# A change to a kernel

A Trainium2 kernel in Tile. Each change is traced through the code before it is run; then its result is given, and at the end why.

## The inputs

From the reference program:

~~~python
D_MODEL = 2048
BATCH = 1
SEQ = 128
DEPTH = 2
DEC_BATCH = 1
DEC_SEQ = 512
PAST_LEN = 128
GRID_W = 64
N_AB = (DEPTH + 1) // 2
N_C = DEPTH // 2
A_HEADS = 8
A_NOPE = 128
A_ROPE = 64
A_VDIM = 128
A_QK = A_NOPE + A_ROPE
Q_LORA = 512
KV_LORA = 256
A_WIDTH = A_HEADS * A_VDIM
B_HEADS = 8
B_DK = 128
B_DV = 128
B_KDIM = B_HEADS * B_DK
B_WIDTH = B_HEADS * B_DV
B_CHUNK = 32
C_HEADS = 16
C_KV_HEADS = 4
C_GROUP = C_HEADS // C_KV_HEADS
C_HEAD_DIM = 128
C_WIDTH = C_HEADS * C_HEAD_DIM
C_KV_WIDTH = C_KV_HEADS * C_HEAD_DIM
WINDOW = 128
C_BLOCK = 128
Q_BLOCK = 128
ROPE_BASE = 10000.0
EPS = 1e-6
NEG_BIG = -1e30
AB_SIZES = (Q_LORA, KV_LORA, A_ROPE, A_WIDTH, B_KDIM, B_KDIM, B_KDIM, B_WIDTH, B_WIDTH)
AB_IN = sum(AB_SIZES)
AB_MIX = A_WIDTH + B_WIDTH
C_SIZES = (C_WIDTH, C_KV_WIDTH, C_KV_WIDTH, C_WIDTH)
C_IN = sum(C_SIZES)
kernel_name = 'hybrid_mla_hgrn2_swa_prefix_dit_step'
_first_inputs = setup_inputs
_narrow_inputs = setup_inputs
~~~

The reference program's inputs, by name, type and shape:

~~~text
x_prompt: float32 [1, 128, 2048]
x_sample: float32 [1, 512, 2048]
cache_ckv: float32 [1, 1, 128, 256]
cache_kpe: float32 [1, 1, 128, 64]
state_hgrn_fwd: float32 [1, 1, 8, 128, 128]
state_hgrn_bwd: float32 [1, 1, 8, 128, 128]
cache_k_c: float32 [1, 1, 128, 4, 128]
cache_v_c: float32 [1, 1, 128, 4, 128]
c: float32 [1, 2048]
c_ctx: float32 [2048]
mod_w_ab: float32 [1, 2048, 6144]
mod_b_ab: float32 [1, 6144]
norm_ab: float32 [1, 2048]
w_in_ab: float32 [1, 2048, 6976]
q_lora_norm: float32 [1, 512]
kv_lora_norm: float32 [1, 256]
w_q_up: float32 [1, 512, 1536]
w_kv_up: float32 [1, 256, 2048]
q_norm_ab: float32 [1, 192]
k_norm_ab: float32 [1, 192]
hgrn_lb_logits: float32 [1, 2, 1024]
hgrn_out_norm: float32 [1, 128]
w_out_ab: float32 [1, 2048, 2048]
mod_w_c: float32 [1, 2048, 6144]
mod_b_c: float32 [1, 6144]
norm_c: float32 [1, 2048]
w_in_c: float32 [1, 2048, 5120]
q_norm_c: float32 [1, 128]
k_norm_c: float32 [1, 128]
sink_c: float32 [1, 16]
w_out_c: float32 [1, 2048, 2048]
~~~

## The kernel

This version passes the check below. Parts that the changes do not touch are left out, as marked.

~~~python
from contextlib import ExitStack, contextmanager
from itertools import chain
import concourse.bass as bass
import concourse.tile as tile
from concourse import mybir
F32 = mybir.dt.float32
F32R = mybir.dt.float32r
U8 = mybir.dt.uint8
AF = mybir.ActivationFunctionType
ALU = mybir.AluOpType
AX = mybir.AxisListType
P = 128
D = 2048
KT = 16
TS = 512
TP = 128
T = TS + TP
HALF = T // 2
EPS = 1e-6
BIG = -1e30
XMIN = -43.0
HEADS = 8
LEVELS = (8, 16, 32, 64)
class Trunk:
    def __init__(self, tc, ctx, io):
        self.tc = tc
        self.nc = tc.nc
        self.ctx = ctx
        self.io = io
        self.n = 0
    def name(self, s):
        self.n += 1
        return f"{s}_{self.n}"
    def t(self, pool, shape, dtype=F32, tag=None, bufs=None):
        kw = {} if bufs is None else {"bufs": bufs}
        return pool.tile(list(shape), dtype, tag=tag, name=self.name(tag), **kw)
    def transpose(self, out, in_):
        k = in_.shape[0]
        self.nc.tensor.transpose(out, in_, self.ident[:k, :k])
    def rsqrt(self, out, v, tmp, add):
        nc = self.nc
        nc.scalar.activation(out, v, AF.Ln, bias=self.bias_of(add, out.shape[0]))
        nc.scalar.activation(out, out, AF.Exp, scale=-0.5)
        nc.vector.tensor_tensor(tmp, out, out, op=ALU.mult)
        nc.vector.scalar_tensor_tensor(tmp, v, add, tmp, op0=ALU.add, op1=ALU.mult)
        nc.vector.tensor_scalar(tmp, tmp, scalar1=-0.5, scalar2=1.5, op0=ALU.mult, op1=ALU.add)
        nc.vector.tensor_tensor(out, out, tmp, op=ALU.mult)
    def bias_of(self, v, parts):
        if v not in self.bias_tiles:
            b = self.t(self.const, [P, 1], tag=f"bias{len(self.bias_tiles)}")
            self.nc.gpsimd.memset(b, float(v))
            self.bias_tiles[v] = b
        return self.bias_tiles[v][:parts]
    def sigmoid(self, out, x):
        nc = self.nc
        nc.scalar.activation(out, x, AF.Exp, scale=-1.0)
        nc.scalar.activation(out, out, AF.Ln, bias=self.bias_of(1.0, out.shape[0]))
        nc.scalar.activation(out, out, AF.Exp, scale=-1.0)
    def split(self, hi, lo, full):
        self.nc.scalar.activation(hi, full, AF.Copy)
        self.nc.vector.tensor_tensor(lo, full, hi.bitcast(F32), op=ALU.subtract)
    def unit(self, src, dup=False):
        nc = self.nc
        k, n = src.shape[1:]
        raw = self.t(self.rawp, [P, k, n], tag="raw")
# ... lines 66 to 73 left out
        return sp
    def three(self, out, w, a, start, stop):
        mm = self.nc.tensor.matmul
        mm(out, lhsT=w[0], rhs=a[0], start=start, stop=False)
        mm(out, lhsT=w[0], rhs=a[1], start=False, stop=False)
        mm(out, lhsT=w[1], rhs=a[0], start=False, stop=stop)
    def coltile(self, w, c0, act, n=P, us=(0, 1)):
        wv = w.rearrange("(u k p) c -> u p k c", p=P, k=8)
        pts = [self.w("acc")[:, :HALF] for _ in range(2)]
# ... lines 83 to 93 left out
    def w(self, tag="w"):
        return self.t(self.psum, [P, 512], tag=tag, bufs=self.banks[tag])
    @contextmanager
    def banked(self, **banks):
        assert sum(banks.values()) == 8
        with self.tc.tile_pool(name=self.name("psum"), bufs=1, space=bass.MemoryType.PSUM, reuse_waits="tile") as p:
            self.psum, self.banks = p, banks
            yield
    def setup(self):
        nc, io, ctx, tc = self.nc, self.io, self.ctx, self.tc
        nc.scalar.preload_act_table_set("natural_log_exp_and_others")
        self.const = ctx.enter_context(tc.tile_pool(name="const", bufs=1))
        self.rawp = ctx.enter_context(tc.tile_pool(name="rawp", bufs=4))
        self.splitp = ctx.enter_context(tc.tile_pool(name="splitp", bufs=3))
        self.act = [ctx.enter_context(tc.tile_pool(name="act0", bufs=8)), None]
        self.dram = ctx.enter_context(tc.tile_pool(name="dram", bufs=1, space=bass.MemoryType.DRAM))
        self.bias_tiles = {}
        self.stream = None
# ... lines 112 to 116 left out
        self.ones = {}
        for v in (1.0, 1 / 128, 1 / 512, 1 / 256, 1 / 192, 0.5 / 192, 1 / 2048):
            o = self.t(c, [P, P], tag=f"ones{len(self.ones)}")
            nc.gpsimd.memset(o, v)
            self.ones[v] = o
        setup = tc.tile_pool(name="setup", bufs=1, side="right", reuse_waits="tile")
        tp = setup.__enter__()
        rows1 = self.t(tp, [P, P], tag="rows")
        for r0, nme, cnt in ((0, "norm_ab", 16), (16, "norm_c", 16), (32, "mod_b_ab", 48), (80, "mod_b_c", 48)):
# ... lines 126 to 132 left out
        for r0, nme in ((38, "q_norm_ab"), (40, "k_norm_ab")):
# ... lines 134 to 142 left out
        ps = self.w()
# ... lines 144 to 149 left out
        self.gq_n, self.gq_r, self.gk_n, self.gk_r = (cv[:, i:i + 1] for i in (38, 39, 40, 41))
# ... lines 151 to 163 left out
        mx = self.t(tp, [P, 16], tag="lbm")
# ... lines 165 to 170 left out
        nc.vector.tensor_tensor(pe, lg, mx, op=ALU.subtract)
        nc.scalar.activation(pe, pe, AF.Exp)
        nc.vector.reciprocal(mx, pe)
        nc.vector.tensor_tensor(pe, pe, mx, op=ALU.mult)
# ... lines 175 to 211 left out
    def pump(self):
        if self.stream is not None:
            next(self.stream, None)
    def modulate(self, l, k, xn):
        nc = self.nc
        for c, (s0, s1) in enumerate(((0, TS), (TS, T))):
            nc.vector.tensor_scalar(xn[:, s0:s1], xn[:, s0:s1], scalar1=self.mod[l + "a"][:, k, c:c + 1],
                                    scalar2=self.mod[l][:, k, c:c + 1], op0=ALU.mult, op1=ALU.add)
        a = self.t(self.act[k // 8], [P, 2, T], F32R, tag="act")
        self.split(a[:, 0], a[:, 1], xn)
        return a
    def start(self):
        nc, tc, io = self.nc, self.tc, self.io
        self.xT = self.t(self.dram, [D, T], tag="xT")
        self.lat = self.t(self.dram, [7 * P, T], tag="lat")
        with tc.tile_pool(name="start", bufs=1, side="right", reuse_waits="tile") as sp:
# ... lines 228 to 243 left out
            R = self.t(sp, [P, T], tag="R")
# ... lines 245 to 252 left out
            W = io["w_in_ab"][0].rearrange("(k p) c -> p k c", p=P)
# ... lines 254 to 293 left out
    def hgrn_setup(self, pool):
        nc, io = self.nc, self.io
        self.masks = self.t(pool, [P, 6, P], U8, tag="masks")
        stage = self.t(pool, [P, 6, P], tag="e")
        nc.sync.dma_start(stage, io["k_masks"])
        nc.vector.tensor_copy(self.masks, stage)
        self.reset = self.t(pool, [P, T], tag="reset")
        nc.gpsimd.memset(self.reset, 1.0)
        nc.gpsimd.memset(self.reset.rearrange("p (b m) -> p b m", m=8)[:, :, 0:1], 0.0)
    CH = ((0, 3), (3, 5))
    def evict_silu(self, pool, pts, tag):
        nc = self.nc
        x = self.t(pool, [P, T], tag=tag)
        s = self.t(self.gatep, [P, T], tag="sil")
        for i, p in enumerate(pts):
            nc.vector.tensor_scalar(x[:, HALF * i:HALF * i + HALF], p, scalar1=XMIN, scalar2=None, op0=ALU.max)
        self.sigmoid(s, x)
        nc.vector.tensor_tensor(x, x, s, op=ALU.mult)
        return x
    def hgrn_head(self, h, pool):
        nc, io, W = self.nc, self.io, self.io["w_in_ab"][0]
# ... lines 315 to 325 left out
        for c0, c1 in self.CH:
# ... lines 327 to 330 left out
        L = t([P, 2, T], "L")
        lf = t([P, 2, T], "lf")
        nc.scalar.activation(L, e, AF.Ln, bias=self.bias_of(1.0, P))
# ... lines 334 to 337 left out
        nc.scalar.activation(L, L, AF.Exp, scale=-1.0)
# ... lines 339 to 341 left out
        K = e
# ... lines 343 to 346 left out
        NB = T // 8
        def at(flat, first, dstep):
            a = flat[:, first:first + 8 * NB]
            return bass.AP(a.tensor, a.offset, [list(a.ap[0]), [dstep, 2], [8, NB]])
        cen = at(bf, 3, T + 1)
        tot = at(bf, 7, T - 7)
        E = t([P, 2, 2, NB], "E")
        TT = t([P, 3, NB], "TT")
# ... lines 355 to 361 left out
        Q = lf
        nc.scalar.activation(Q[:, ::-1], b, AF.Exp)
        nc.vector.tensor_tensor(Q, Q, q.unsqueeze(1).to_broadcast([P, 2, T]), op=ALU.mult)
        nc.scalar.activation(b, b, AF.Exp, scale=-1.0)
        nc.vector.tensor_tensor(K, K, b, op=ALU.mult)
        PS = t([P, 5, P], "PS")
# ... lines 368 to 370 left out
        def select(dst, mi, mm):
            for c0, c1 in self.CH:
                p = self.w()
                for c in range(c0, c1):
                    mm(p[:, P * (c - c0):P * (c - c0) + P], c)
                nc.vector.copy_predicated(dst[:, c0:c1], self.masks[:, mi].unsqueeze(1).to_broadcast([P, c1 - c0, P]),
                                          p[:, :P * (c1 - c0)].rearrange("p (c d) -> p c d", d=P))
# ... lines 378 to 388 left out
        for li, m in enumerate(LEVELS):
            nb = T // (2 * m)
            def pairs(flat, c):
                a = flat[:, P * c:P * c + 1]
                return bass.AP(a.tensor, a.offset, [list(a.ap[0]), [2 * m, P // (2 * m)], [T + m, 2], [1, m]])
            def part(flat):
                a = flat[:, 0:1]
                return bass.AP(a.tensor, a.offset, [list(a.ap[0]), [T + m, 2], [2 * m, nb], [1, m]])
# ... lines 397 to 403 left out
            def neighbour(slot):
                a = tf[:, slot * NB + 1:slot * NB + 2]
                return bass.AP(a.tensor, a.offset, [list(a.ap[0]), [NB - 1, 2], [2, nb], [0, m]])
# ... lines 407 to 411 left out
            TT = nt
# ... lines 413 to 420 left out
        S = t([P, 2, 4, P], "S")
        for d, (nme, first) in enumerate((("state_hgrn_fwd", 0), ("state_hgrn_bwd", 3))):
            nc.sync.dma_start(S[:, d, first], io[nme][0, 0, h])
        for d, order in ((0, (0, 1, 2)), (1, (3, 2, 1))):
# ... lines 425 to 435 left out
        for c0, c1 in self.CH:
# ... lines 437 to 444 left out
        gate = self.evict_silu(pool, self.coltile(W, col(5952), self.h), "gate")
        nc.vector.tensor_scalar(gate, gate, scalar1=self.hg, scalar2=None, op0=ALU.mult)
        mix = t([P, T], "mix")
# ... lines 448 to 456 left out
        return mix
    def rope(self, x, table, sw):
        nc = self.nc
        nc.vector.tensor_tensor(sw, sw, table[:, 1], op=ALU.mult)
        nc.vector.tensor_tensor(x, x, table[:, 0], op=ALU.mult)
        nc.vector.tensor_tensor(x, x, sw, op=ALU.add)
    def swap(self, out, x, half):
        for i in range(0, P, 2 * half):
            self.nc.sync.dma_start(out[i:i + half], x[i + half:i + 2 * half])
            self.nc.sync.dma_start(out[i + half:i + 2 * half], x[i:i + half])
    def attn_gate(self, h):
        x = self.evict_silu(self.gatep, self.coltile(self.io["w_in_ab"][0], 832 + P * h, self.h), "lat")
        self.nc.sync.dma_start(self.gates[P * h:P * h + P], x)
    def mla_setup(self, pool, tp):
        nc, io = self.nc, self.io
# ... lines 472 to 475 left out
        def latent(j0, n, gain, tag):
# ... lines 477 to 487 left out
            R = u([P, T], "latR")
# ... lines 489 to 496 left out
        self.ckv = t([P, 2, 2, 6 * P], "ckv", F32R)
# ... lines 498 to 525 left out
        self.kss = t([P, 6 * P], "kss")
        sq = t([P, 6 * P], "ksq")
# ... lines 528 to 534 left out
        sw = t([P, TS], "sw")
        self.swap(sw, kp[:, P:5 * P], 32)
        self.rope(kp[:, P:5 * P], self.tabA, sw)
        self.kr = t([P, 2, 6 * P], "kr", F32R)
        self.split(self.kr[:, 0], self.kr[:, 1], kp)
        ql = latent(0, 4, self.q_lora_g, "ql")
        self.ql = []
        for j in range(4):
            a = t([P, 2, T], "qlh", F32R, bufs=4)
            self.split(a[:, 0], a[:, 1], ql[j])
            self.ql.append(a)
    def mla_pair(self, j, pool, pair, left):
        nc, io = self.nc, self.io
        t = lambda shape, tag, dt=F32, **k: self.t(pool, shape, dt, tag=tag, **k)
        u = lambda shape, tag, dt=F32, **k: self.t(pair, shape, dt, tag=tag, **k)
        l = lambda shape, tag, dt=F32, **k: self.t(left, shape, dt, tag=tag, **k)
        HS = [slice(HALF * i, HALF * i + HALF) for i in range(2)]
        wq = io["w_q_up"][0].rearrange("(k p) c -> p k c", p=P)
        wk = io["w_kv_up"][0].rearrange("(k p) c -> p k c", p=P)
        rawq = self.t(self.rawp, [P, 2, 4, P], tag="raw")
        for i in range(2):
            c0 = 192 * (2 * j + i)
            nc.sync.dma_start(rawq[:, i], wq[:, :, c0:c0 + P])
        spq = self.t(self.splitp, [P, 2, 2, 4, P], F32R, tag="split")
        self.split(spq[:, 0], spq[:, 1], rawq)
        rawr = self.t(self.rawp, [P, 4, P], tag="raw")
        for i in range(2):
            c0 = 192 * (2 * j + i) + P
            nc.sync.dma_start(rawr[:, :, 64 * i:64 * i + 64], wq[:, :, c0:c0 + 64])
        spr = self.t(self.splitp, [P, 2, 4, P], F32R, tag="split")
        self.split(spr[:, 0], spr[:, 1], rawr)
        rawk = self.t(self.rawp, [P, 2, 512], tag="raw")
        nc.sync.dma_start(rawk, wk[:, :, 512 * j:512 * j + 512])
        spk = self.t(self.splitp, [P, 2, 2, 512], F32R, tag="split")
        self.split(spk[:, 0], spk[:, 1], rawk)
        def up(ws, n, post):
            for i in range(2):
                p = self.w()[:, :HALF]
                for k in range(4):
                    self.three(p, (ws[0][:, k], ws[1][:, k]), (self.ql[k][:, 0, HS[i]], self.ql[k][:, 1, HS[i]]),
                               start=k == 0, stop=k == 3)
                post(p, HS[i])
        qr = u([P, T], "qr")
        sqr = u([P, T], "sqr")
        def post_r(p, s):
            nc.scalar.activation(sqr[:, s], p, AF.Square)
            nc.vector.tensor_scalar(qr[:, s], p, scalar1=self.gq_r, scalar2=None, op0=ALU.mult)
        up((spr[:, 0], spr[:, 1]), P, post_r)
        sw = t([P, TS], "sw")
        self.swap(sw, qr[:, :TS], 32)
        self.rope(qr[:, :TS], self.tabA, sw)
        qrh = l([P, 2, T], "qrh", F32R)
        self.split(qrh[:, 0], qrh[:, 1], qr)
        v = l([P, 6, 256], "vA")
        for g in range(3):
            p = self.w()
            for i in range(2):
                tt = 2 * g + i
                for k in range(2):
                    rhs = [spk[:, hl, k].rearrange("p (h c) -> p h c", c=256)[:, :, P:] for hl in range(2)]
                    lh = [self.ckv[:, k, hl, P * tt:P * tt + P] for hl in range(2)]
                    self.three(p[:, 256 * i:256 * i + 256].rearrange("p (h c) -> p h c", c=P), lh, rhs,
                               start=k == 0, stop=k == 1)
            nc.scalar.activation(v[:, 2 * g:2 * g + 2], p.rearrange("p (i c) -> p i c", c=256), AF.Copy)
        for i in range(2):
            h = 2 * j + i
            qh = l([P, 2, T], "qh", F32R, bufs=2)
            sqn = u([P, T], "sqn")
            def post_n(p, s):
                nc.scalar.activation(sqn[:, s], p, AF.Square)
                nc.scalar.activation(qh[:, 0, s], p, AF.Copy, scale=self.gq_n)
                nc.vector.scalar_tensor_tensor(qh[:, 1, s], p, self.gq_n, qh[:, 0, s].bitcast(F32),
                                               op0=ALU.mult, op1=ALU.subtract)
            up((spq[:, 0, i], spq[:, 1, i]), P, post_n)
            ps = self.w()
            r0 = 64 * i
            for b in range(5):
                s = slice(P * b, P * b + P)
                nc.tensor.matmul(ps[:, b:b + 1], lhsT=sqn[:, s], rhs=self.ones[1.0][:, 0:1], start=True, stop=False)
                nc.tensor.matmul(ps[:, b:b + 1], lhsT=sqr[r0:r0 + 64, s], rhs=self.ones[1.0][r0:r0 + 64, 0:1],
                                 start=False, stop=True)
            rq = u([P, 5], "rq", bufs=2)
            nrq = u([P, 5], "nrq", bufs=2)
            self.rsqrt(rq, ps[:, 0:5], nrq, 192 * EPS)
            nc.vector.tensor_scalar(nrq, rq, scalar1=-1.0, scalar2=None, op0=ALU.mult)
            kh = l([P, 2, 6 * P], "kh", F32R, bufs=2)
            ksq = t([P, 6 * P], "ksq")
            for g in range(2):
                p = self.w()[:, :384]
                s = slice(384 * g, 384 * g + 384)
                for k in range(2):
                    self.three(p, [spk[:, hl, k, 256 * i:256 * i + P] for hl in range(2)],
                               [self.ckv[:, k, hl, s] for hl in range(2)], start=k == 0, stop=k == 1)
                nc.scalar.activation(ksq[:, s], p, AF.Square)
                nc.scalar.activation(kh[:, 0, s], p, AF.Copy, scale=self.gk_n)
                nc.vector.scalar_tensor_tensor(kh[:, 1, s], p, self.gk_n, kh[:, 0, s].bitcast(F32),
                                               op0=ALU.mult, op1=ALU.subtract)
            Rk = u([P, 6 * P], "Rk", bufs=2)
            for g in range(2):
                p = self.w()[:, :384]
                s = slice(384 * g, 384 * g + 384)
                nc.tensor.matmul(p, lhsT=self.ones[1 / 192], rhs=ksq[:, s], start=True, stop=True)
                nc.vector.tensor_tensor(ksq[:, s], p, self.kss[:, s], op=ALU.add)
            tmpk = u([P, 6 * P], "tmpk")
            self.rsqrt(Rk, ksq, tmpk, EPS)
            gate = u([P, T], "gateA")
            nc.sync.dma_start(gate, self.gates[P * h:P * h + P])
            o1 = self.w("o")
            for b in (4, 0, 1, 2, 3):
                qs = slice(P * b, P * b + P)
                keys = ((0, 320), (320, 640)) if b < 4 else ((640, 768),)
                s = l([P, 640], "s", bufs=2)
                mx = u([P, 4], "mx", bufs=2)
                for g, (k0, k1) in enumerate(keys):
                    p = self.w()[:, :k1 - k0]
                    self.three(p, [qh[:, hl, qs] for hl in range(2)], [kh[:, hl, k0:k1] for hl in range(2)], True, False)
                    lr = [qrh[r0:r0 + 64, hl, qs] for hl in range(2)]
                    rr = [self.kr[r0:r0 + 64, hl, k0:k1] for hl in range(2)]
                    self.three(p, lr, rr, False, True)
                    nc.vector.tensor_tensor_reduce(s[:, k0 - keys[0][0]:k1 - keys[0][0]], in0=p, in1=Rk[:, k0:k1],
                                                   scale=1.0, scalar=-3e38, op0=ALU.mult, op1=ALU.max,
                                                   accum_out=mx[:, g:g + 1])
                m1 = mx[:, len(keys) - 1:len(keys)]
                nc.vector.scalar_tensor_tensor(mx[:, 2:3], mx[:, 0:1], m1, nrq[:, b:b + 1], op0=ALU.max, op1=ALU.mult)
                nk = keys[-1][1] - keys[0][0]
                nc.scalar.activation(s[:, :nk], s[:, :nk], AF.Exp, bias=mx[:, 2:3], scale=rq[:, b:b + 1],
                                     accum_out=mx[:, 3:4])
                nc.vector.reciprocal(mx[:, 3:4], mx[:, 3:4])
                nc.vector.tensor_scalar(s[:, :nk], s[:, :nk], scalar1=mx[:, 3:4], scalar2=None, op0=ALU.mult)
                pT = l([P, 5, P], "pT", bufs=2)
                for c0, c1 in (((0, 3), (3, 5)) if b < 4 else ((0, 1),)):
                    p = self.w()
                    for c in range(c0, c1):
                        self.transpose(p[:, P * (c - c0):P * (c - c0) + P], s[:, P * c:P * c + P])
                    nc.scalar.activation(pT[:, c0:c1], p[:, :P * (c1 - c0)].rearrange("p (c d) -> p c d", d=P), AF.Copy)
                od = o1[:, qs] if b < 4 else self.w()[:, :P]
                ks = range(5) if b < 4 else (5,)
                for n, c in enumerate(ks):
                    nc.tensor.matmul(od, lhsT=v[:, c, P * i:P * i + P], rhs=pT[:, n], start=n == 0, stop=n == len(ks) - 1)
                if b == 4:
                    nc.vector.tensor_tensor(gate[:, TS:], od, gate[:, TS:], op=ALU.mult)
            nc.vector.tensor_tensor(gate[:, :TS], o1, gate[:, :TS], op=ALU.mult)
            nc.sync.dma_start(self.mix[P * h:P * h + P], gate)
    def load_mix(self, pool, k):
        x = self.t(pool, [P, T], tag="mixin", bufs=2)
        self.nc.sync.dma_start(x, self.mix[P * k:P * k + P])
        a = self.t(self.act[k // 8], [P, 2, T], F32R, tag="act")
        self.split(a[:, 0], a[:, 1], x)
        return a
    PARTS = ((0, 0, HALF, 0), (1, 0, TS - HALF, 0), (1, TS - HALF, HALF, 1))
    def residual(self, l, f, pts, x):
        nc = self.nc
        for i, a, b, c in self.PARTS:
            s = slice(HALF * i + a, HALF * i + b)
            nc.vector.scalar_tensor_tensor(x[:, s], pts[i][:, a:b], self.mod[l][:, 32 + f, c:c + 1], x[:, s],
                                           op0=ALU.mult, op1=ALU.add)
    def out_b(self, f, act, pool):
        x = self.t(pool, [P, T], tag="xb", bufs=2)
        self.nc.sync.dma_start(x, self.xT[P * f:P * f + P])
        self.residual("ab", f, self.coltile(self.io["w_out_ab"][0], P * f, act, us=(1,)), x)
        self.nc.sync.dma_start(self.xb[P * f:P * f + P], x)
    def out_ab(self, act, sp):
        nc, tc, io = self.nc, self.tc, self.io
        self.x1 = self.t(self.dram, [D, T], tag="x1")
        acc = self.t(sp, [P, T], tag="acc")
# ... lines 700 to 710 left out
        R = self.t(sp, [P, T], tag="R")
# ... lines 712 to 722 left out
    def out_c(self):
        nc, tc, io = self.nc, self.tc, self.io
        with tc.tile_pool(name="oc", bufs=1, side="right", reuse_waits="tile") as sp:
# ... lines 726 to 741 left out
    KEYS = ((0, 384), (0, 512), (128, 640), (256, 640), (640, 768))
    BAND = (0, 384, 384, 256)
    def gqa_group(self, g, pool, cp):
        nc, io, W = self.nc, self.io, self.io["w_in_c"][0]
        t = lambda shape, tag, dt=F32, **k: self.t(pool, shape, dt, tag=tag, **k)
        HS = [slice(HALF * i, HALF * i + HALF) for i in range(2)]
        k = t([P, T], "k")
        sq = t([P, T], "sqc")
        R = t([P, T], "Rc")
# ... lines 751 to 761 left out
        sw = t([P, TS], "swc")
        self.swap(sw, k[:, :TS], 64)
        self.rope(k[:, :TS], self.tabC, sw)
        kh = t([P, 2, 6 * P], "khc", F32R, bufs=2)
# ... lines 766 to 786 left out
        for h in range(4 * g, 4 * g + 4):
# ... lines 788 to 807 left out
            for b in (4, 0, 1, 2, 3):
                qs = slice(P * b, P * b + P)
                k0, k1 = self.KEYS[b]
                n = k1 - k0
                p = self.w()[:, :n]
                self.three(p, [qh[:, hl, qs] for hl in range(2)], [kh[:, hl, k0:k1] for hl in range(2)], True, True)
                s = t([P, 512], "sc", bufs=3)[:, :n]
                mx = t([P, 4], "mxc", bufs=3)
                m0 = self.BAND[b] if b < 4 else 0
                if b == 4:
                    band = self.band[:, 0:P]
                else:
                    band = self.band[:, (0, 3 * P, 3 * P, 2 * P)[b]:(0, 3 * P, 3 * P, 2 * P)[b] + n]
                nc.vector.tensor_tensor_reduce(s, in0=p, in1=band, scale=1.0, scalar=-3e38, op0=ALU.add, op1=ALU.max,
                                               accum_out=mx[:, 0:1])
                nc.vector.scalar_tensor_tensor(mx[:, 1:2], mx[:, 0:1], rq[:, b:b + 1], sk, op0=ALU.mult, op1=ALU.max)
                nc.vector.tensor_scalar(mx[:, 2:3], mx[:, 1:2], scalar1=-1.0, scalar2=None, op0=ALU.mult)
                nc.scalar.activation(s, s, AF.Exp, bias=mx[:, 2:3], scale=rq[:, b:b + 1], accum_out=mx[:, 0:1])
                nc.scalar.activation(mx[:, 1:2], sk, AF.Exp, bias=mx[:, 2:3])
                nc.vector.tensor_tensor(mx[:, 3:4], mx[:, 0:1], mx[:, 1:2], op=ALU.add)
                nc.vector.reciprocal(mx[:, 3:4], mx[:, 3:4])
                nc.vector.tensor_scalar(s, s, scalar1=mx[:, 3:4], scalar2=None, op0=ALU.mult)
                pT = t([P, 4, P], "pTc", bufs=2)
                p = self.w()
                nb = n // P
                for c in range(nb):
                    self.transpose(p[:, P * c:P * c + P], s[:, P * c:P * c + P])
                nc.scalar.activation(pT[:, :nb], p[:, :n].rearrange("p (c d) -> p c d", d=P), AF.Copy)
                od = o1[:, qs] if b < 4 else self.w()[:, :P]
                for c in range(nb):
                    nc.tensor.matmul(od, lhsT=v[:, k0 // P + c], rhs=pT[:, c], start=c == 0, stop=c == nb - 1)
                if b == 4:
                    nc.scalar.activation(o[:, TS:], od, AF.Copy)
            nc.scalar.activation(o[:, :TS], o1, AF.Copy)
            outs.append((h, o))
            def finish(h, o):
                gate = self.evict_silu(pool, self.coltile(W, 3072 + P * h, self.h), "gatec")
                nc.vector.tensor_tensor(o, o, gate, op=ALU.mult)
                nc.sync.dma_start(self.mix[P * h:P * h + P], o)
# ... lines 847 to 850 left out
    def run(self):
        nc, tc, io = self.nc, self.tc, self.io
        with self.banked(w=8):
            self.setup()
        pool = lambda name, side="right", bufs=1: tc.tile_pool(name=name, bufs=bufs, side=side, reuse_waits="tile")
        self.mix = self.t(self.dram, [D, T], tag="mix")
        self.gates = self.t(self.dram, [D // 2, T], tag="gates")
# ... lines 858 to 878 left out
        with pool("pair") as pair, pool("aleft", "left") as left, self.banked(acc=2, w=4, o=1, m=1):
            act = [None] * KT
            for k in range(8, 16):
                x = self.t(left, [P, T], tag="xb", bufs=2)
                nc.sync.dma_start(x, self.mix[P * k:P * k + P])
                act[k] = self.t(self.act[0], [P, 2, T], F32R, tag="act")
                self.split(act[k][:, 0], act[k][:, 1], x)
            for j in range(HEADS // 2):
                self.mla_pair(j, ap, pair, left)
                for f in range(4 * j, 4 * j + 4):
                    self.out_b(f, act, left)
        apool.__exit__(None, None, None)
        with (pool("gatep", "left") as self.gatep, pool("act1c", "left", 8) as self.act[1],
              self.banked(acc=2, w=4, o=1, m=1)):
            with pool("oab") as sp:
# ... lines 894 to 912 left out
def body(tc, io):
    with ExitStack() as ctx:
        Trunk(tc, ctx, io).run()
_INS = ['x_prompt', 'x_sample', 'cache_ckv', 'cache_kpe', 'state_hgrn_fwd', 'state_hgrn_bwd', 'cache_k_c', 'cache_v_c',
# ... lines 917 to 919 left out
_OUTS = [('y_prompt', (1, 128, 2048)), ('y_sample', (1, 512, 2048)), ('new_ckv', (1, 1, 128, 256)),
         ('new_kpe', (1, 1, 128, 64)), ('new_hgrn_fwd', (1, 1, 8, 128, 128)), ('new_hgrn_bwd', (1, 1, 8, 128, 128)),
         ('new_k_c', (1, 1, 128, 4, 128)), ('new_v_c', (1, 1, 128, 4, 128))]
def _rope_table(rot):
    import numpy as np
    n = rot // 4
    row = np.repeat(np.arange(TS // 64, dtype=np.float32), 64)
    col = np.tile(np.arange(64, dtype=np.float32), TS // 64)
    inv = (np.float32(10000.0) ** (-np.arange(n, dtype=np.float32) / np.float32(n))).astype(np.float32)
    ang = np.concatenate([row[:, None] * inv, col[:, None] * inv], axis=-1).astype(np.float32).T
    cos, sin = np.cos(ang), np.sin(ang)
    c = np.concatenate([cos, cos], axis=0)
    s = np.concatenate([-sin, sin], axis=0)
    rep = P // rot
    return np.ascontiguousarray(np.stack([np.tile(c, (rep, 1)), np.tile(s, (rep, 1))], axis=1).astype(np.float32))
# ... lines 935 to 941 left out
    same = s // 8 == t // 8
# ... lines 943 to 950 left out
    band = np.concatenate([zero, nxt, zero, prev, zero, zero, nxt], axis=1)
    return {"k_ident": ident, "k_sel": sel, "k_masks": masks, "k_band": np.ascontiguousarray(band),
            "k_ropeA": _rope_table(64), "k_ropeC": _rope_table(128)}
def kernel(**inputs):
# ... lines 955 to 960 left out
    arrays, io = {}, {}
# ... lines 962 to 965 left out
    for full, a in arrays.items():
        io[full[3:-5]] = nc.dram_tensor(full, a.shape, _mybir.dt.from_np(a.dtype), kind="ExternalInput").ap()
    for name, shape in _OUTS:
        io[name] = nc.dram_tensor(f"out_{name}_dram", shape, F32, kind="ExternalOutput").ap()
# ... lines 970 to 974 left out
~~~

## The check

Each version is built for the chip and then run in the instruction-level simulator with its race detector on. The run must end, and the outputs must be finite and agree with the reference within bounds. A version can fail by a data race, a semaphore race, a deadlock, NaN or inf, wrong values, a read of memory that it has not written, or a refusal by the build. The simulator fills memory that was never written with NaN and refuses most reads of bytes that still belong to an earlier tile. Tile gives a tile its slot at its first write; tiles of one tag take their slots in the order in which the code first writes them, while other ready work may be reordered; a deadlock over slots is found when the kernel is built. The race detector takes semaphore waits and drains, with what follows from them, as order. Queue order serves between TensorE's matmuls and transposes, except in the row-tile case below; on another engine it does not order a compute instruction's write after an earlier compute instruction's read, whatever the distance. It also counts as data races, when nothing orders them, two engines on one PSUM bank and 32-partition quadrant, reads included; two matmuls from different row tiles of one tiling mode into one bank and quadrant; and two Pool instructions in which different Q7 cores both read or both write the same 16 partitions, the cores being counted from each operand's start partition. A wait on an engine's compute instruction covers its earlier compute instructions. Most reads of SBUF or PSUM bytes last written under another tensor's name are refused, padding included.

## Change 1, to the kernel above

~~~diff
--- before.py
+++ after.py
@@ -119,6 +119,10 @@
             o = self.t(c, [P, P], tag=f"ones{len(self.ones)}")
             nc.gpsimd.memset(o, v)
             self.ones[v] = o
+        self.halves = self.t(c, [P, 2], tag="halves")
+        nc.gpsimd.memset(self.halves, 0.0)
+        for i in range(2):
+            nc.gpsimd.memset(self.halves[64 * i:64 * i + 64, i:i + 1], 1.0)
         setup = tc.tile_pool(name="setup", bufs=1, side="right", reuse_waits="tile")
         tp = setup.__enter__()
         rows1 = self.t(tp, [P, P], tag="rows")
@@ -543,138 +547,181 @@
             a = t([P, 2, T], "qlh", F32R, bufs=4)
             self.split(a[:, 0], a[:, 1], ql[j])
             self.ql.append(a)
-    def mla_pair(self, j, pool, pair, left):
-        nc, io = self.nc, self.io
-        t = lambda shape, tag, dt=F32, **k: self.t(pool, shape, dt, tag=tag, **k)
-        u = lambda shape, tag, dt=F32, **k: self.t(pair, shape, dt, tag=tag, **k)
-        l = lambda shape, tag, dt=F32, **k: self.t(left, shape, dt, tag=tag, **k)
-        HS = [slice(HALF * i, HALF * i + HALF) for i in range(2)]
-        wq = io["w_q_up"][0].rearrange("(k p) c -> p k c", p=P)
-        wk = io["w_kv_up"][0].rearrange("(k p) c -> p k c", p=P)
-        rawq = self.t(self.rawp, [P, 2, 4, P], tag="raw")
+    def mla_pools(self, pool, pair, left):
+        self.At = lambda shape, tag, dt=F32, **k: self.t(pool, shape, dt, tag=tag, **k)
+        self.Au = lambda shape, tag, dt=F32, **k: self.t(pair, shape, dt, tag=tag, **k)
+        self.Al = lambda shape, tag, dt=F32, **k: self.t(left, shape, dt, tag=tag, **k)
+        self.rq, self.kv_of = {}, {}
+    def q_up(self, w, post):
         for i in range(2):
-            c0 = 192 * (2 * j + i)
-            nc.sync.dma_start(rawq[:, i], wq[:, :, c0:c0 + P])
-        spq = self.t(self.splitp, [P, 2, 2, 4, P], F32R, tag="split")
-        self.split(spq[:, 0], spq[:, 1], rawq)
-        rawr = self.t(self.rawp, [P, 4, P], tag="raw")
+            s = slice(HALF * i, HALF * i + HALF)
+            p = self.w()[:, :HALF]
+            for k in range(4):
+                self.three(p, (w[:, 0, k], w[:, 1, k]), (self.ql[k][:, 0, s], self.ql[k][:, 1, s]),
+                           start=k == 0, stop=k == 3)
+            post(p, s)
+    def rope_queries(self, j):
+        nc = self.nc
+        wq = self.io["w_q_up"][0].rearrange("(k p) c -> p k c", p=P)
+        raw = self.t(self.rawp, [P, 4, P], tag="raw")
         for i in range(2):
             c0 = 192 * (2 * j + i) + P
-            nc.sync.dma_start(rawr[:, :, 64 * i:64 * i + 64], wq[:, :, c0:c0 + 64])
-        spr = self.t(self.splitp, [P, 2, 4, P], F32R, tag="split")
-        self.split(spr[:, 0], spr[:, 1], rawr)
-        rawk = self.t(self.rawp, [P, 2, 512], tag="raw")
-        nc.sync.dma_start(rawk, wk[:, :, 512 * j:512 * j + 512])
-        spk = self.t(self.splitp, [P, 2, 2, 512], F32R, tag="split")
-        self.split(spk[:, 0], spk[:, 1], rawk)
-        def up(ws, n, post):
-            for i in range(2):
-                p = self.w()[:, :HALF]
-                for k in range(4):
-                    self.three(p, (ws[0][:, k], ws[1][:, k]), (self.ql[k][:, 0, HS[i]], self.ql[k][:, 1, HS[i]]),
-                               start=k == 0, stop=k == 3)
-                post(p, HS[i])
-        qr = u([P, T], "qr")
-        sqr = u([P, T], "sqr")
-        def post_r(p, s):
-            nc.scalar.activation(sqr[:, s], p, AF.Square)
+            nc.sync.dma_start(raw[:, :, 64 * i:64 * i + 64], wq[:, :, c0:c0 + 64])
+        w = self.t(self.splitp, [P, 2, 4, P], F32R, tag="split")
+        self.split(w[:, 0], w[:, 1], raw)
+        qr = self.Au([P, T], "qr")
+        sq = self.Au([P, T], "sq")
+        self.qr = qr
+        def post(p, s):
+            nc.scalar.activation(sq[:, s], p, AF.Square)
             nc.vector.tensor_scalar(qr[:, s], p, scalar1=self.gq_r, scalar2=None, op0=ALU.mult)
-        up((spr[:, 0], spr[:, 1]), P, post_r)
-        sw = t([P, TS], "sw")
+        self.q_up(w, post)
+        yield
+        sw = self.At([P, TS], "sw")
         self.swap(sw, qr[:, :TS], 32)
+        ps = self.w()
+        for b in range(5):
+            nc.tensor.matmul(ps[:, 2 * b:2 * b + 2], lhsT=sq[:, P * b:P * b + P], rhs=self.halves, start=True, stop=True)
+        self.ssr = self.Au([P, 2, 5], "ssr", bufs=2)
+        nc.vector.tensor_copy(self.ssr, ps[:, 0:10].rearrange("p (b i) -> p i b", i=2))
+        yield
         self.rope(qr[:, :TS], self.tabA, sw)
-        qrh = l([P, 2, T], "qrh", F32R)
-        self.split(qrh[:, 0], qrh[:, 1], qr)
-        v = l([P, 6, 256], "vA")
+        yield
+    def head_prep(self, h):
+        nc = self.nc
+        i = h % 2
+        wq = self.io["w_q_up"][0].rearrange("(k p) c -> p k c", p=P)
+        wk = self.io["w_kv_up"][0].rearrange("(k p) c -> p k c", p=P)
+        raw = self.t(self.rawp, [P, 6, P], tag="raw")
+        nc.sync.dma_start(raw[:, 0:4], wq[:, :, 192 * h:192 * h + P])
+        nc.sync.dma_start(raw[:, 4:6], wk[:, :, 256 * h:256 * h + P])
+        w = self.t(self.splitp, [P, 2, 6, P], F32R, tag="split")
+        self.split(w[:, 0], w[:, 1], raw)
+        kh = self.Al([P, 2, 6 * P], "kh", F32R, bufs=2)
+        ksq = self.At([P, 6 * P], "ksq")
+        for g in range(2):
+            p = self.w()[:, :384]
+            s = slice(384 * g, 384 * g + 384)
+            for k in range(2):
+                self.three(p, [w[:, hl, 4 + k] for hl in range(2)], [self.ckv[:, k, hl, s] for hl in range(2)],
+                           start=k == 0, stop=k == 1)
+            nc.scalar.activation(ksq[:, s], p, AF.Square)
+            nc.scalar.activation(kh[:, 0, s], p, AF.Copy, scale=self.gk_n)
+            nc.vector.scalar_tensor_tensor(kh[:, 1, s], p, self.gk_n, kh[:, 0, s].bitcast(F32),
+                                           op0=ALU.mult, op1=ALU.subtract)
+        yield
+        qh = self.Al([P, 2, T], "qh", F32R, bufs=2)
+        sq = self.Au([P, T], "sq")
+        def post(p, s):
+            nc.scalar.activation(sq[:, s], p, AF.Square)
+            nc.scalar.activation(qh[:, 0, s], p, AF.Copy, scale=self.gq_n)
+            nc.vector.scalar_tensor_tensor(qh[:, 1, s], p, self.gq_n, qh[:, 0, s].bitcast(F32),
+                                           op0=ALU.mult, op1=ALU.subtract)
+        self.q_up(w[:, :, 0:4], post)
+        yield
+        Rk = self.Au([P, 6 * P], "Rk", bufs=2)
+        for g in range(2):
+            p = self.w()[:, :384]
+            s = slice(384 * g, 384 * g + 384)
+            nc.tensor.matmul(p, lhsT=self.ones[1 / 192], rhs=ksq[:, s], start=True, stop=True)
+            nc.vector.tensor_tensor(ksq[:, s], p, self.kss[:, s], op=ALU.add)
+        ps = self.w()
+        for b in range(5):
+            nc.tensor.matmul(ps[:, b:b + 1], lhsT=sq[:, P * b:P * b + P], rhs=self.ones[1.0][:, 0:1],
+                             start=True, stop=True)
+        ss = self.Au([P, 5], "ss")
+        nc.vector.tensor_tensor(ss, ps[:, 0:5], self.ssr[:, i], op=ALU.add)
+        yield
+        self.rsqrt(Rk, ksq, self.Au([P, 6 * P], "tmpk"), EPS)
+        yield
+        rq = self.Au([P, 5], "rq", bufs=2)
+        nrq = self.Au([P, 5], "nrq", bufs=2)
+        self.rsqrt(rq, ss, nrq, 192 * EPS)
+        nc.vector.tensor_scalar(nrq, rq, scalar1=-1.0, scalar2=None, op0=ALU.mult)
+        self.prep = (qh, kh, Rk, rq, nrq)
+        yield
+    def pair_values(self, j):
+        nc = self.nc
+        wk = self.io["w_kv_up"][0].rearrange("(k p) c -> p k c", p=P)
+        raw = self.t(self.rawp, [P, 2, 2, P], tag="raw")
+        for i in range(2):
+            c0 = 256 * (2 * j + i) + P
+            nc.sync.dma_start(raw[:, i], wk[:, :, c0:c0 + P])
+        w = self.t(self.splitp, [P, 2, 2, 2, P], F32R, tag="split")
+        self.split(w[:, 0], w[:, 1], raw)
+        v = self.Al([P, 6, 256], "vA")
         for g in range(3):
             p = self.w()
             for i in range(2):
                 tt = 2 * g + i
                 for k in range(2):
-                    rhs = [spk[:, hl, k].rearrange("p (h c) -> p h c", c=256)[:, :, P:] for hl in range(2)]
-                    lh = [self.ckv[:, k, hl, P * tt:P * tt + P] for hl in range(2)]
-                    self.three(p[:, 256 * i:256 * i + 256].rearrange("p (h c) -> p h c", c=P), lh, rhs,
-                               start=k == 0, stop=k == 1)
+                    self.three(p[:, 256 * i:256 * i + 256].rearrange("p (h c) -> p h c", c=P),
+                               [self.ckv[:, k, hl, P * tt:P * tt + P] for hl in range(2)],
+                               [w[:, hl, :, k] for hl in range(2)], start=k == 0, stop=k == 1)
             nc.scalar.activation(v[:, 2 * g:2 * g + 2], p.rearrange("p (i c) -> p i c", c=256), AF.Copy)
-        for i in range(2):
-            h = 2 * j + i
-            qh = l([P, 2, T], "qh", F32R, bufs=2)
-            sqn = u([P, T], "sqn")
-            def post_n(p, s):
-                nc.scalar.activation(sqn[:, s], p, AF.Square)
-                nc.scalar.activation(qh[:, 0, s], p, AF.Copy, scale=self.gq_n)
-                nc.vector.scalar_tensor_tensor(qh[:, 1, s], p, self.gq_n, qh[:, 0, s].bitcast(F32),
-                                               op0=ALU.mult, op1=ALU.subtract)
-            up((spq[:, 0, i], spq[:, 1, i]), P, post_n)
-            ps = self.w()
-            r0 = 64 * i
-            for b in range(5):
-                s = slice(P * b, P * b + P)
-                nc.tensor.matmul(ps[:, b:b + 1], lhsT=sqn[:, s], rhs=self.ones[1.0][:, 0:1], start=True, stop=False)
-                nc.tensor.matmul(ps[:, b:b + 1], lhsT=sqr[r0:r0 + 64, s], rhs=self.ones[1.0][r0:r0 + 64, 0:1],
-                                 start=False, stop=True)
-            rq = u([P, 5], "rq", bufs=2)
-            nrq = u([P, 5], "nrq", bufs=2)
-            self.rsqrt(rq, ps[:, 0:5], nrq, 192 * EPS)
-            nc.vector.tensor_scalar(nrq, rq, scalar1=-1.0, scalar2=None, op0=ALU.mult)
-            kh = l([P, 2, 6 * P], "kh", F32R, bufs=2)
-            ksq = t([P, 6 * P], "ksq")
-            for g in range(2):
-                p = self.w()[:, :384]
-                s = slice(384 * g, 384 * g + 384)
-                for k in range(2):
-                    self.three(p, [spk[:, hl, k, 256 * i:256 * i + P] for hl in range(2)],
-                               [self.ckv[:, k, hl, s] for hl in range(2)], start=k == 0, stop=k == 1)
-                nc.scalar.activation(ksq[:, s], p, AF.Square)
-                nc.scalar.activation(kh[:, 0, s], p, AF.Copy, scale=self.gk_n)
-                nc.vector.scalar_tensor_tensor(kh[:, 1, s], p, self.gk_n, kh[:, 0, s].bitcast(F32),
-                                               op0=ALU.mult, op1=ALU.subtract)
-            Rk = u([P, 6 * P], "Rk", bufs=2)
-            for g in range(2):
-                p = self.w()[:, :384]
-                s = slice(384 * g, 384 * g + 384)
-                nc.tensor.matmul(p, lhsT=self.ones[1 / 192], rhs=ksq[:, s], start=True, stop=True)
-                nc.vector.tensor_tensor(ksq[:, s], p, self.kss[:, s], op=ALU.add)
-            tmpk = u([P, 6 * P], "tmpk")
-            self.rsqrt(Rk, ksq, tmpk, EPS)
-            gate = u([P, T], "gateA")
-            nc.sync.dma_start(gate, self.gates[P * h:P * h + P])
-            o1 = self.w("o")
-            for b in (4, 0, 1, 2, 3):
-                qs = slice(P * b, P * b + P)
-                keys = ((0, 320), (320, 640)) if b < 4 else ((640, 768),)
-                s = l([P, 640], "s", bufs=2)
-                mx = u([P, 4], "mx", bufs=2)
-                for g, (k0, k1) in enumerate(keys):
-                    p = self.w()[:, :k1 - k0]
-                    self.three(p, [qh[:, hl, qs] for hl in range(2)], [kh[:, hl, k0:k1] for hl in range(2)], True, False)
-                    lr = [qrh[r0:r0 + 64, hl, qs] for hl in range(2)]
-                    rr = [self.kr[r0:r0 + 64, hl, k0:k1] for hl in range(2)]
-                    self.three(p, lr, rr, False, True)
-                    nc.vector.tensor_tensor_reduce(s[:, k0 - keys[0][0]:k1 - keys[0][0]], in0=p, in1=Rk[:, k0:k1],
-                                                   scale=1.0, scalar=-3e38, op0=ALU.mult, op1=ALU.max,
-                                                   accum_out=mx[:, g:g + 1])
-                m1 = mx[:, len(keys) - 1:len(keys)]
-                nc.vector.scalar_tensor_tensor(mx[:, 2:3], mx[:, 0:1], m1, nrq[:, b:b + 1], op0=ALU.max, op1=ALU.mult)
-                nk = keys[-1][1] - keys[0][0]
-                nc.scalar.activation(s[:, :nk], s[:, :nk], AF.Exp, bias=mx[:, 2:3], scale=rq[:, b:b + 1],
-                                     accum_out=mx[:, 3:4])
-                nc.vector.reciprocal(mx[:, 3:4], mx[:, 3:4])
-                nc.vector.tensor_scalar(s[:, :nk], s[:, :nk], scalar1=mx[:, 3:4], scalar2=None, op0=ALU.mult)
-                pT = l([P, 5, P], "pT", bufs=2)
-                for c0, c1 in (((0, 3), (3, 5)) if b < 4 else ((0, 1),)):
-                    p = self.w()
-                    for c in range(c0, c1):
-                        self.transpose(p[:, P * (c - c0):P * (c - c0) + P], s[:, P * c:P * c + P])
-                    nc.scalar.activation(pT[:, c0:c1], p[:, :P * (c1 - c0)].rearrange("p (c d) -> p c d", d=P), AF.Copy)
-                od = o1[:, qs] if b < 4 else self.w()[:, :P]
-                ks = range(5) if b < 4 else (5,)
-                for n, c in enumerate(ks):
-                    nc.tensor.matmul(od, lhsT=v[:, c, P * i:P * i + P], rhs=pT[:, n], start=n == 0, stop=n == len(ks) - 1)
-                if b == 4:
-                    nc.vector.tensor_tensor(gate[:, TS:], od, gate[:, TS:], op=ALU.mult)
-            nc.vector.tensor_tensor(gate[:, :TS], o1, gate[:, :TS], op=ALU.mult)
-            nc.sync.dma_start(self.mix[P * h:P * h + P], gate)
+        self.v = v
+    def rope_split(self):
+        self.qrh = self.Al([P, 2, T], "qrh", F32R)
+        self.split(self.qrh[:, 0], self.qrh[:, 1], self.qr)
+    def head_attention(self, h):
+        nc = self.nc
+        qh, kh, Rk, rq, nrq = self.prep
+        qrh, kr = self.qrh, self.kr
+        i = h % 2
+        rows = slice(64 * i, 64 * i + 64)
+        gate = self.Au([P, T], "gateA")
+        nc.sync.dma_start(gate, self.gates[P * h:P * h + P])
+        o1 = None
+        def probabilities(b):
+            qs = slice(P * b, P * b + P)
+            keys = ((0, 320), (320, 640)) if b < 4 else ((640, 768),)
+            s = self.Al([P, 640], "s", bufs=2)
+            mx = self.Au([P, 4], "mx", bufs=3)
+            for g, (k0, k1) in enumerate(keys):
+                p = self.w()[:, :k1 - k0]
+                self.three(p, [qh[:, hl, qs] for hl in range(2)], [kh[:, hl, k0:k1] for hl in range(2)], True, False)
+                self.three(p, [qrh[rows, hl, qs] for hl in range(2)], [kr[rows, hl, k0:k1] for hl in range(2)],
+                           False, True)
+                nc.vector.tensor_tensor_reduce(s[:, k0 - keys[0][0]:k1 - keys[0][0]], in0=p, in1=Rk[:, k0:k1],
+                                               scale=1.0, scalar=-3e38, op0=ALU.mult, op1=ALU.max,
+                                               accum_out=mx[:, g:g + 1])
+            m1 = mx[:, len(keys) - 1:len(keys)]
+            nc.vector.scalar_tensor_tensor(mx[:, 2:3], mx[:, 0:1], m1, nrq[:, b:b + 1], op0=ALU.max, op1=ALU.mult)
+            nk = keys[-1][1] - keys[0][0]
+            nc.scalar.activation(s[:, :nk], s[:, :nk], AF.Exp, bias=mx[:, 2:3], scale=rq[:, b:b + 1],
+                                 accum_out=mx[:, 3:4])
+            nc.vector.reciprocal(mx[:, 3:4], mx[:, 3:4])
+            nc.vector.tensor_scalar(s[:, :nk], s[:, :nk], scalar1=mx[:, 3:4], scalar2=None, op0=ALU.mult)
+            return s
+        def values(b, s, o1):
+            pT = self.Al([P, 5, P], "pT", bufs=2)
+            for c0, c1 in (((0, 3), (3, 5)) if b < 4 else ((0, 1),)):
+                p = self.w()
+                for c in range(c0, c1):
+                    self.transpose(p[:, P * (c - c0):P * (c - c0) + P], s[:, P * c:P * c + P])
+                nc.scalar.activation(pT[:, c0:c1], p[:, :P * (c1 - c0)].rearrange("p (c d) -> p c d", d=P), AF.Copy)
+            od = o1[:, P * b:P * b + P] if b < 4 else self.w()[:, :P]
+            ks = range(5) if b < 4 else (5,)
+            for n, c in enumerate(ks):
+                nc.tensor.matmul(od, lhsT=self.v[:, c, P * i:P * i + P], rhs=pT[:, n],
+                                 start=n == 0, stop=n == len(ks) - 1)
+            if b == 4:
+                nc.vector.tensor_tensor(gate[:, TS:], od, gate[:, TS:], op=ALU.mult)
+        order = (4, 0, 1, 2, 3)
+        held = None
+        for b in order + (None,):
+            new = None if b is None else (b, probabilities(b))
+            yield
+            if held is not None:
+                if held[0] == 4:
+                    if i == 0:
+                        self.pair_values(h // 2)
+                    o1 = self.w("o")
+                values(*held, o1)
+                yield
+            held = new
+        nc.vector.tensor_tensor(gate[:, :TS], o1, gate[:, :TS], op=ALU.mult)
+        nc.sync.dma_start(self.mix[P * h:P * h + P], gate)
     def load_mix(self, pool, k):
         x = self.t(pool, [P, T], tag="mixin", bufs=2)
         self.nc.sync.dma_start(x, self.mix[P * k:P * k + P])
@@ -740,7 +787,6 @@
                         dst = io["y_sample"][0, P * i:P * i + P] if i < 4 else io["y_prompt"][0]
                         nc.sync.dma_start(dst[:, 512 * (f // 4):512 * (f // 4) + 512], y)
     KEYS = ((0, 384), (0, 512), (128, 640), (256, 640), (640, 768))
-    BAND = (0, 384, 384, 256)
     def gqa_group(self, g, pool, cp):
         nc, io, W = self.nc, self.io, self.io["w_in_c"][0]
         t = lambda shape, tag, dt=F32, **k: self.t(pool, shape, dt, tag=tag, **k)
@@ -805,7 +851,7 @@
             sk = self.sink[:, h:h + 1]
             o1 = self.w("o")
             o = t([P, T], "oc", bufs=4)
-            for b in (4, 0, 1, 2, 3):
+            def probabilities(b):
                 qs = slice(P * b, P * b + P)
                 k0, k1 = self.KEYS[b]
                 n = k1 - k0
@@ -813,13 +859,9 @@
                 self.three(p, [qh[:, hl, qs] for hl in range(2)], [kh[:, hl, k0:k1] for hl in range(2)], True, True)
                 s = t([P, 512], "sc", bufs=3)[:, :n]
                 mx = t([P, 4], "mxc", bufs=3)
-                m0 = self.BAND[b] if b < 4 else 0
-                if b == 4:
-                    band = self.band[:, 0:P]
-                else:
-                    band = self.band[:, (0, 3 * P, 3 * P, 2 * P)[b]:(0, 3 * P, 3 * P, 2 * P)[b] + n]
-                nc.vector.tensor_tensor_reduce(s, in0=p, in1=band, scale=1.0, scalar=-3e38, op0=ALU.add, op1=ALU.max,
-                                               accum_out=mx[:, 0:1])
+                m0 = (0, 3 * P, 3 * P, 2 * P, 0)[b]
+                nc.vector.tensor_tensor_reduce(s, in0=p, in1=self.band[:, m0:m0 + n], scale=1.0, scalar=-3e38,
+                                               op0=ALU.add, op1=ALU.max, accum_out=mx[:, 0:1])
                 nc.vector.scalar_tensor_tensor(mx[:, 1:2], mx[:, 0:1], rq[:, b:b + 1], sk, op0=ALU.mult, op1=ALU.max)
                 nc.vector.tensor_scalar(mx[:, 2:3], mx[:, 1:2], scalar1=-1.0, scalar2=None, op0=ALU.mult)
                 nc.scalar.activation(s, s, AF.Exp, bias=mx[:, 2:3], scale=rq[:, b:b + 1], accum_out=mx[:, 0:1])
@@ -827,17 +869,26 @@
                 nc.vector.tensor_tensor(mx[:, 3:4], mx[:, 0:1], mx[:, 1:2], op=ALU.add)
                 nc.vector.reciprocal(mx[:, 3:4], mx[:, 3:4])
                 nc.vector.tensor_scalar(s, s, scalar1=mx[:, 3:4], scalar2=None, op0=ALU.mult)
+                return s
+            def values(b, s):
+                k0, k1 = self.KEYS[b]
+                nb = (k1 - k0) // P
                 pT = t([P, 4, P], "pTc", bufs=2)
                 p = self.w()
-                nb = n // P
                 for c in range(nb):
                     self.transpose(p[:, P * c:P * c + P], s[:, P * c:P * c + P])
-                nc.scalar.activation(pT[:, :nb], p[:, :n].rearrange("p (c d) -> p c d", d=P), AF.Copy)
-                od = o1[:, qs] if b < 4 else self.w()[:, :P]
+                nc.scalar.activation(pT[:, :nb], p[:, :P * nb].rearrange("p (c d) -> p c d", d=P), AF.Copy)
+                od = o1[:, P * b:P * b + P] if b < 4 else self.w()[:, :P]
                 for c in range(nb):
                     nc.tensor.matmul(od, lhsT=v[:, k0 // P + c], rhs=pT[:, c], start=c == 0, stop=c == nb - 1)
                 if b == 4:
                     nc.scalar.activation(o[:, TS:], od, AF.Copy)
+            held = None
+            for b in (4, 0, 1, 2, 3, None):
+                new = None if b is None else (b, probabilities(b))
+                if held is not None:
+                    values(*held)
+                held = new
             nc.scalar.activation(o[:, :TS], o1, AF.Copy)
             outs.append((h, o))
             def finish(h, o):
@@ -876,20 +927,33 @@
                     self.mla_setup(ap, ap0)
                 for h in range(4, HEADS):
                     self.attn_gate(h)
-        with pool("pair") as pair, pool("aleft", "left") as left, self.banked(acc=2, w=4, o=1, m=1):
+        with pool("pair") as pair, pool("aleft", "left") as left, self.banked(acc=2, w=5, o=1):
+            stream, self.stream = self.stream, None
             act = [None] * KT
             for k in range(8, 16):
                 x = self.t(left, [P, T], tag="xb", bufs=2)
                 nc.sync.dma_start(x, self.mix[P * k:P * k + P])
                 act[k] = self.t(self.act[0], [P, 2, T], F32R, tag="act")
                 self.split(act[k][:, 0], act[k][:, 1], x)
-            for j in range(HEADS // 2):
-                self.mla_pair(j, ap, pair, left)
-                for f in range(4 * j, 4 * j + 4):
+            self.mla_pools(ap, pair, left)
+            for _ in chain(self.rope_queries(0), self.head_prep(0)):
+                pass
+            for h in range(HEADS):
+                if h % 2 == 0:
+                    self.rope_split()
+                side = iter(())
+                if h + 1 < HEADS:
+                    side = chain(self.rope_queries(h // 2 + 1) if h % 2 else (), self.head_prep(h + 1))
+                for _ in self.head_attention(h):
+                    next(side, None)
+                for _ in side:
+                    pass
+                for f in (2 * h, 2 * h + 1):
                     self.out_b(f, act, left)
         apool.__exit__(None, None, None)
         with (pool("gatep", "left") as self.gatep, pool("act1c", "left", 8) as self.act[1],
               self.banked(acc=2, w=4, o=1, m=1)):
+            self.stream = stream
             with pool("oab") as sp:
                 for k in range(8):
                     x = self.t(sp, [P, T], tag="mixin", bufs=2)
~~~

### Trace

1. The hunks, in order.
- setup: new tile `halves` [128, 2] and three Pool memsets, the last starting at partition 64.
- `mla_pair` is split into `mla_pools`, `q_up`, `rope_queries`, `head_prep`, `pair_values`, `rope_split`, `head_attention`. Tags: raw, split, qr, sq (replaces sqr and sqn), ssr, ss, sw, ksq, kh, qh, Rk, tmpk, rq, nrq, vA, qrh, gateA, s, mx (now 3 slots), pT; PSUM w and o.
- `BAND` is removed.
- `gqa_group`: the block loop becomes `probabilities` and `values`, one block apart; band offset `m0`.
- run: banks acc=2, w=5, o=1, no m; `self.stream` is parked and restored; heads interleave with the next head's preparation; `out_b` runs twice per head.

2. The `halves` memsets on Pool. `memset(self.halves, 0.0)` starts at partition 0, so core k writes partitions 16k..16k+15 and cores 4-7 write 64..127. Trip i=0 writes `halves[0:64, 0:1]` from partition 0: cores 0-3 on 0..63, the same cores as the zero fill. Trip i=1 writes `halves[64:128, 1:2]` from partition 64. Counted from the start partition, as the check counts, core 0 writes 64..79, core 1 80..95, core 2 96..111 and core 3 112..127. The zero fill wrote those groups with cores 4, 5, 6 and 7. Is anything ordering them? The Trainium skill, GPSIMD Engine Reference, states that consecutive Pool instructions are no barrier between cores and that a semaphore wait on the producer is needed. The zero fill and trip i=1 share bytes of one tile, so the access history links them and a wait there is possible.

3. Neighbours of trip i=1 on Pool. Before it stand seven `memset(o, v)` on the `ones` tiles, 128 partitions from 0. After it come `memset(b, float(v))` in `bias_of`, [128, 1] from partition 0, and the two `reset` memsets. Each puts core 4 on partitions 64..79, where trip i=1 puts core 0. The check's rule is per 16 partitions, not per byte. A wait on the zero fill would cover the `ones` fills issued before it, but not a later instruction. The bias and `reset` tiles are other tiles than `halves`, so no data dependency ties them to trip i=1. The first reader of `halves` is the matmul in `rope_queries(0)`, which comes after the `bias_of(1.0, ...)` fill and the `reset` fills are used. No printed line makes a later Pool write wait for trip i=1. Every printed Pool instruction of the passing version starts at partition 0, so this pairing is new in the printed code. Parts of setup are left out. On the printed lines this is an unordered pair of the kind the detector counts as a data race.

4. Legality and values of the new sums. `matmul(ps[:, 2*b:2*b+2], lhsT=sq[...], rhs=self.halves, start=True, stop=True)` has K=128, M=128, N=2, fp32 on both sides. Trips b=0, 2, 4 write columns 0:2, 4:6, 8:10. Column 2b+i is the sum of squares over rows 64i..64i+63, which is head 2j+i's rope part. Each start clears bits and leaves data, and nothing accumulates afterwards. The rearrange `"p (b i) -> p i b"` makes `ssr[:, i]` five values. `ss = ps[:, 0:5] + ssr[:, i]` has one PSUM input and equals the old two-matmul sum. `sq` is written over both halves, columns 0:320 and 320:640, before it is read.

5. Weight indices. `head_prep(h)` loads `wq` columns 192h..192h+128 into `raw[:, 0:4]` and `wk` columns 256h..256h+128 into `raw[:, 4:6]`; all six rows are written before the split. The old key slice was 512j+256i = 256h. `pair_values` loads 256h+128..256h+256, ending at 2048 for h=7. `w[:, hl, :, k]` has shape [128, 2, 128], head by column, matching the output view of 256 columns. The largest new split tile is 2·6·128·4 = 6144 bytes, below the old 8192.

6. Generator order. `head_attention` yields 6 + 5 = 11 times; `side` has 5 steps for even h and 3 + 5 = 8 for odd h, so `self.prep` is reassigned during head h. Head h unpacks `self.prep` on its first advance, before `next(side)`, so it keeps its own tiles. For h=1, `rope_queries(1)` sets `self.ssr` before `head_prep(2)` reads `ssr[:, 0]`; `head_prep(3)` reads `ssr[:, 1]` of the same tile. `self.v` is set at even h just before `values(4, ...)` and stays for odd h. At h=7 `side` is empty.

7. Slots, in program order.
- qh, kh, Rk, rq, nrq have 2 slots: heads h and h+1 are live, and h+2 is written during h+1, after head h's last read.
- qrh has 1 slot: `rope_split` at h=2 follows all of head 1.
- qr has 1 slot: rewritten during h=1, last read by the split before h=0.
- sq has 1 slot: the rope tile's matmuls are in side step 2, the next write in step 5.
- vA has 1 slot: rewritten in h=2, last read in h=1.
- s has 2 slots: the order is prob(4), prob(0), values(4), prob(1), so the third write follows the release of the first.
- gateA and o have 1 slot each, released at the end of the head.
- Every w tile is read within the step that writes it.
No tile waits on a later instruction, so no cycle forms here.

8. PSUM. 2+5+1 = 8 meets the assert. With `self.stream` set to None, `pump` does nothing, so the missing m tag is not requested through it. The groups into `o1` for b = 0..3 are issued one after another, columns 0:128 up to 384:512, and each closes before the next start. The row tiles at 0 and 64 go to different w tiles, and a reused bank passes through a VectorE read first. Whether the parked stream is finished before `mod["c"]` is read lies in coltile, mod_pieces, out_ab and run, which are left out.

9. `gqa_group`. `m0` gives 0, 384, 384, 256, 0 with n = 384, 512, 512, 384, 128, the same slices as before, ending at 896 = 7·128. sc has 3 slots with two live. `nb·P` equals n. The final `None` trip runs `values(3)` before `o1` is copied out.

10. Space and coverage. The pair pool loses one 2560-byte tile and gains a few small ones; `halves` adds one padded tile. `out_b` covers f = 0, 1 at h=0 and 14, 15 at h=7, all sixteen.

11. Weighing. Steps 4 to 10 show no refusal by the build, no slot cycle and no wrong index. The one fault that follows from printed lines is in steps 2 and 3: the Pool memset starting at partition 64 against full-width Pool writes from partition 0, met in setup or at the first later Pool fill. It would vanish only if the builder added waits across unrelated Pool tiles, which the code does not show. The stream drain of step 8 would come later and is undecided. The forecast is a data race.

Verdict before the run: it fails with a data race (chance of passing: 36 in 100).

### Result

The version passed the check.

## Why change 1 passed

A near version failed with a data race:

~~~text
PsumBankConflict: PSUM bank conflict (core 0): PE WRITE(w_1277_9622) and the earlier PE WRITE(w_1277_9622) both use PSUM bank 3, partitions 0-31, and nothing orders them: the earlier instruction is PE instruction #6340 and engine PE is only synchronized with PE instructions through #6327. PSUM collision: two Tensor Engine matmuls from different row tiles (stationary operands at SBUF partitions 0 and 64, tiling mode 64x128) write the same PSUM bank quadrant (partitions 0-127 and 0-127) without ordering. The PE array runs different row tiles of one tiling mode concurrently; on trn2 this is NRT error 1004 (PSUM_COLLISION) at 4 or more fp32 columns per matmul and silently wrong sums at 1-2 colum [cut]
~~~

From that version to this one:

~~~diff
--- before.py
+++ after.py
@@ -120,4 +120,8 @@
             nc.gpsimd.memset(o, v)
             self.ones[v] = o
+        self.halves = self.t(c, [P, 2], tag="halves")
+        nc.gpsimd.memset(self.halves, 0.0)
+        for i in range(2):
+            nc.gpsimd.memset(self.halves[64 * i:64 * i + 64, i:i + 1], 1.0)
         setup = tc.tile_pool(name="setup", bufs=1, side="right", reuse_waits="tile")
         tp = setup.__enter__()
@@ -578,10 +582,7 @@
         ps = self.w()
         for b in range(5):
-            for i in range(2):
-                r = slice(64 * i, 64 * i + 64)
-                nc.tensor.matmul(ps[:, 5 * i + b:5 * i + b + 1], lhsT=sq[r, P * b:P * b + P],
-                                 rhs=self.ones[1.0][r, 0:1], start=True, stop=True)
+            nc.tensor.matmul(ps[:, 2 * b:2 * b + 2], lhsT=sq[:, P * b:P * b + P], rhs=self.halves, start=True, stop=True)
         self.ssr = self.Au([P, 2, 5], "ssr", bufs=2)
-        nc.vector.tensor_copy(self.ssr, ps[:, 0:10].rearrange("p (i b) -> p i b", b=5))
+        nc.vector.tensor_copy(self.ssr, ps[:, 0:10].rearrange("p (b i) -> p i b", i=2))
         yield
         self.rope(qr[:, :TS], self.tabA, sw)
~~~

The riskiest place is the per-head sum of squares in `rope_queries`, where both heads' sums land in one PSUM tile, `ps`. The near version summed `sq[r, P * b:P * b + P]` with `r = slice(64 * i, 64 * i + 64)`, alternating i=0 and i=1 into that tile. This fits the message: stationary operands at partitions 0 and 64, tiling mode 64x128, both writes in one tile. The message names no source line, but these are the only matmuls that differ.

The message states the deciding rule, and the Trainium skill, PSUM — Partial Sum Buffer, agrees: writes from different row tiles of one tiling mode into one bank and quadrant need explicit ordering. At one column per matmul, both give silently wrong sums on a chip.

This version issues `lhsT=sq[:, P * b:P * b + P], rhs=self.halves` over all 128 rows, so there is one row tile and queue order serves. Column i of `halves` is 1.0 on rows 64i..64i+63 and 0.0 elsewhere, so column 2b+i holds head 2j+i, and `"p (b i) -> p i b"` regroups the ten columns.

The original kernel also used 64-row matmuls into `ps`, but with a single `r0 = 64 * i` per tile. The score matmuls here likewise keep one `rows` per head. A chip run: not run.

The trace in hindsight. Step 3 went wrong in its conclusion: "On the printed lines this is an unordered pair of the kind the detector counts as a data race". The check does speak of 16 partitions, as the step said, but the step closed on an absence, "No printed line makes a later Pool write wait". The printed kernel holds no explicit wait at all; Tile generates them, so the absence proved nothing. Step 11 carried the error into the forecast: "The one fault that follows from printed lines" was no fault. The detector reported no such race. Likely the zero fill, which shares bytes, got a wait. Step 4 noted K=128 without seeing that it avoids the row-tile conflict. The counts in steps 4 to 10 hold, and the undecided stream question of step 8 produced no fault.

To carry over. When a change puts sums over partitions 0..63 and 64..127 into one PSUM tile, check whether 64-row matmuls from both starts write the same bank, or whether one 128-row matmul against a mask replaces them. In a Tile kernel, a missing printed wait between Pool fills of different tiles is not by itself evidence of a race.
